# A change to a kernel

A Trainium2 kernel in Tile. Each change is traced through the code before it is run; then its result is given, and at the end why.

## The inputs

From the reference program:

~~~python
D_MODEL = 2048
BATCH = 1
SEQ = 256
DEPTH = 1
CTX_LEN = 256
GRID_W = 64
HEAD_DIM = D_MODEL // 16
N_HEADS_A = 8
N_KV_A = 2
GQA_GROUP = N_HEADS_A // N_KV_A
WINDOW = 128
BLOCK = 128
N_HEADS_B = 8
NB_ROWS = 8
NB_COLS = 16
D_FF = ((8 * D_MODEL // 3 + 255) // 256) * 256
CONV_W = 3
ROPE_BASE = 10000.0
EPS = 1e-6
NEG_INF = -1e30
W_QA = N_HEADS_A * HEAD_DIM
W_KA = N_KV_A * HEAD_DIM
W_B = N_HEADS_B * HEAD_DIM
SPLIT_WIDTHS = (W_QA, W_KA, W_KA, W_B, W_B, W_B, D_MODEL, D_MODEL)
SPLIT_POINTS = tuple(sum(SPLIT_WIDTHS[:i + 1]) for i in range(len(SPLIT_WIDTHS) - 1))
D_IN = sum(SPLIT_WIDTHS)
kernel_name = 'hybrid_dit_window_gqa_natten_convffn'
_drawn_inputs = setup_inputs
def setup_inputs(seed: int = 0) -> dict:
    key = jax.random.key(seed)
    ks = jax.random.split(key, 20)
    def nrm(k, shape, scale):
        return jax.random.normal(k, shape, jnp.float32) * scale
    def gain(k):
        return 1.0 + nrm(k, (DEPTH, D_MODEL), 0.05)
    return {
        'x': nrm(ks[0], (BATCH, SEQ, D_MODEL), 1.0),
        'c': nrm(ks[1], (BATCH, D_MODEL), 1.0),
        'ctx': nrm(ks[2], (BATCH, CTX_LEN, D_MODEL), 1.0),
        'c_ctx': nrm(ks[3], (D_MODEL,), 1.0),
        'w_mod': nrm(ks[4], (DEPTH, D_MODEL, 6 * D_MODEL), D_MODEL ** -0.5),
        'b_mod': nrm(ks[5], (DEPTH, 6 * D_MODEL), 0.01),
        'g_attn_pre': gain(ks[6]),
        'g_attn_post': gain(ks[7]),
        'g_ffn_pre': gain(ks[8]),
        'g_ffn_post': gain(ks[9]),
        'w_in': nrm(ks[10], (DEPTH, D_MODEL, D_IN), D_MODEL ** -0.5),
        'sink_a': nrm(ks[11], (DEPTH, N_HEADS_A), 1.0),
        'rpb_b': nrm(ks[12], (DEPTH, N_HEADS_B, 2 * NB_ROWS - 1, 2 * NB_COLS - 1), 0.5),
        'w_br_a': nrm(ks[13], (DEPTH, W_QA, D_MODEL), W_QA ** -0.5),
        'w_br_b': nrm(ks[14], (DEPTH, W_B, D_MODEL), W_B ** -0.5),
        'w_o': nrm(ks[15], (DEPTH, D_MODEL, D_MODEL), D_MODEL ** -0.5),
        'w_up': nrm(ks[16], (DEPTH, D_MODEL, 2 * D_FF), D_MODEL ** -0.5),
        'conv_w': nrm(ks[17], (DEPTH, CONV_W, 2 * D_FF), CONV_W ** -0.5),
        'conv_b': nrm(ks[18], (DEPTH, 2 * D_FF), 0.01),
        'w_down': nrm(ks[19], (DEPTH, D_FF, D_MODEL), D_FF ** -0.5),
    }
def setup_inputs(seed=0):
    import zlib
    import numpy as np
    out = dict(_drawn_inputs(seed))
    spreads = {}
    factors = {'b_mod': 2.933, 'sink_a': 8.0, 'conv_b': 8.0}
    for name, (base, spread) in spreads.items():
        noise = np.random.default_rng([zlib.crc32(name.encode()), seed]).standard_normal(out[name].shape)
        drawn = base * np.exp(spread * noise) if base else spread * noise
        out[name] = jnp.asarray(drawn.astype(out[name].dtype))
    for name, factor in factors.items():
        out[name] = (out[name] * factor).astype(out[name].dtype)
    return out
~~~

## The kernel

This version passes the check below. Parts that the changes do not touch are left out, as marked.

~~~python
from contextlib import ExitStack
import numpy as np
import concourse.bass as bass
import concourse.tile as tile
from concourse import mybir
from concourse._compat import with_exitstack
from concourse.masks import make_identity
F32 = mybir.dt.float32
F32R = mybir.dt.float32r
AF = mybir.ActivationFunctionType
ALU = mybir.AluOpType
P = 128
D = 2048
KT = D // P
S = 256
L = 256
T2 = S + L
HD = 128
NHA, NKVA, NHB = 8, 2, 8
GRP = NHA // NKVA
DFF = 5632
FT = DFF // P
NMOD = 96
EPS = 1e-6
NEG = -1e30
SCALE = HD ** -0.5
C_BMOD = 0
# ... lines 28 to 31 left out
C_CW = 160
C_CB = C_CW + 3 * 2 * FT
C_SINK = C_CB + 2 * FT
NCOL = C_SINK + NHA
B_V = 0
B_Q = 10
B_BR = B_Q + 16
B_WO = B_BR + 48
B_UP = B_WO + 16
B_DN = B_UP + 88
NBLK = B_DN + 44
NK1 = 6
NK2 = NKVA + NHB - NK1
ND = 4
SW = (KT - ND) * P // 4
KW = (NKVA + NHB) * P
@with_exitstack
def layer_kernel(ctx, tc, xc, xt, ccol, crow, wm_sc, wm_sd, wm_sh, wm_b, cols, wk, wkt, ws, rope, mask_a, bias_b, out):
    nc = tc.nc
    sync = nc.sync
    cp = ctx.enter_context(tc.tile_pool(name="cp", bufs=1))
    wp = ctx.enter_context(tc.tile_pool(name="wp", bufs=2))
    up = ctx.enter_context(tc.tile_pool(name="up", bufs=2))
    ps = ctx.enter_context(tc.tile_pool(name="ps", bufs=1, space=bass.MemoryType.PSUM))
    def acc(name):
        return ps.tile([P, 512], F32, tag="a", bufs=6, name=name)
    def bank(name):
        return ps.tile([P, 512], F32, tag="b", bufs=2, name=name)
    col = cp.tile([P, NCOL], F32, name="col")
    cc = cp.tile([P, KT, 32], F32, name="cc")
    ident = cp.tile([P, P], F32, name="ident")
    modx = cp.tile([P, 64], F32, name="modx")
    gcol = cp.tile([P, 2, KT], F32, name="gcol")
    bgc = cp.tile([P, KT], F32, name="bgc")
    eps = cp.tile([P, 1], F32, name="eps")
# ... lines 67 to 69 left out
    sel = cp.tile([P, 2], F32, name="sel")
    sel_ = nc.vector.tensor_reduce(
        out=sel[:], in_=ident[:].rearrange("p (j w) -> p w j", j=4)[:, 0:2, :], axis=mybir.AxisListType.X, op=ALU.add)
    c2 = col[:, C_CW : C_CW + 2 * KT].rearrange("p (k v) -> p k v", v=2)
    def warm_table(fn, nm, src):
        t = up.tile([P, 1], F32, tag="warm", bufs=1, name=f"warm_{nm}")
        return nc.scalar.activation(t[:], src, fn).ins
    cp.tile([P, 80], F32, name="rim")
# ... lines 78 to 80 left out
    x1d = tc.dram_tile([P, 2, D], F32, name="x1d")
    sild = tc.dram_tile([2 * KT, P], F32, name="sild")
    ggd = tc.dram_tile([2, KT, P], F32, name="ggd")
    shd = tc.dram_tile([2, D], F32, name="shd")
    nraw = [0]
    nmod = [0]
    def raw_block(src, shape=(P, 2048), parts=1):
        nraw[0] += 1
        r = wp.tile([P, 2048], F32, tag="raw", bufs=4, name=f"raw{nraw[0]}")
        n = int(np.prod(shape[1:]))
        v = r[:, :n]
        for q in range(0, n, n // parts):
            w = slice(q, q + n // parts) if parts > 1 else slice(None)
            sync.dma_start(out=v[:, w] if len(shape) == 2 else v.rearrange("p (a b) -> p a b", a=shape[1]), in_=src[:, w] if parts > 1 else src)
        return v
    def split(hi, lo, src, after=None):
        with ExitStack() as es:
            if after:
                es.enter_context(tc.issue_after(after[0]))
            a_ = nc.scalar.activation(hi, src, AF.Copy)
        with ExitStack() as es:
            if after:
                es.enter_context(tc.issue_after(after[1]))
            v_ = nc.vector.tensor_tensor(out=lo, in0=src, in1=hi, op=ALU.subtract)
        return a_.ins, v_.ins
    def halves(r, off, pool=None, after=None):
        n = r.shape[-1]
        b = 1 if pool else 2
        h, lo = (
            (pool or wp).tile([P, 2048 + 128], F32R, tag=f"w{q}", bufs=b, name=f"w{q}{nraw[0]}")[:, off : off + 2048]
            for q in "hl")
        for q in (slice(0, n // 2), slice(n // 2, n)):
            last[:] = split(h[:, q], lo[:, q], r[:, q], after)
        return h, lo
    srcs = [(wk[k, :, : NK1 * P], (P, NK1 * P)) for k in range(2)]
    srcs += [(wk[2 * g : 2 * g + 2, :, : NK1 * P].rearrange("k p n -> p k n"), (P, 2, NK1 * P)) for g in range(1, 8)]
    b0 = len(srcs)
    srcs += [(ws[i], (P, 2048)) for i in range(NBLK)]
    raws, parts, nblk, place, queue, last = {}, {q: None for q in range(b0)}, [b0], {}, {}, []
    def load_to(i):
        for q in range(min(i, len(srcs) - 1) + 1):
            if q not in raws:
                raws[q] = raw_block(*srcs[q])
    def split_to(i):
        load_to(i)
        for q in range(min(i, len(srcs) - 1) + 1):
            if q not in parts:
                parts[q] = halves(raws[q], 8 if q - b0 < B_Q else 0, place.get(q), queue.get(q))
    def block(ahead=2, split=True):
        i = nblk[0]
        nblk[0] += 1
        split_to(i + 1 if split else i)
        load_to(i + ahead)
        return parts[i]
    def mm2(pt, wh, wl, act, k0, n, kk0, first, last, step=P, off=0):
        for i in range(n):
            a = act[:, kk0 + i]
            w = slice((k0 + i) * step + off, (k0 + i) * step + off + P)
            nc.tensor.matmul(pt[:, :], wh[:, w], a, start=first and i == 0, stop=False, skip_group_check=True)
            nc.tensor.matmul(pt[:, :S], wl[:, w], a[:, 0], start=False, stop=last and i == n - 1, skip_group_check=True)
    def add_halves(out_, pt, nm):
        t = up.tile([P, S], F32, tag="half", bufs=2, name=f"half_{nm}")
        a_ = nc.scalar.activation(t[:], pt[:, S:], AF.Copy)
        v_ = nc.vector.tensor_tensor(out=out_, in0=pt[:, :S], in1=t[:], op=ALU.add)
        return a_.ins, v_.ins
    def rstd_of(pt, dst):
        nc.scalar.activation(dst, pt, AF.Sqrt, scale=1.0 / D, bias=eps[:, 0:1])
        return nc.vector.reciprocal(dst, dst).ins
    held, mod_end = [], [48]
    def load_mod():
        if nmod[0] + len(held) < mod_end[0]:
            held.append(raw_block(wm_b[nmod[0] + len(held)]))
    def mods(n, row, ahead=1):
        for _ in range(min(n, mod_end[0] - nmod[0])):
            if not held:
                load_mod()
            r = held.pop(0)
            j = nmod[0]
            nmod[0] += 1
            if ahead:
                load_mod()
            nc.vector.scalar_tensor_tensor(
                out=r, in0=r, scalar=1.0, in1=row, op0=ALU.mult, op1=ALU.mult, accum_out=modx[:, j : j + 1])
    def silu_row(pool, tag="crb", bufs=1, v=0, like=F32):
        r = pool.tile([P, D + (0 if like == F32 else 128)], like, tag=tag, bufs=bufs, name=f"crb{v}_{nmod[0]}")
        r = r if like == F32 else r[:, :D].bitcast(F32)
        sync.dma_start(out=r, in_=sild[v * KT : v * KT + KT].rearrange("a b -> (a b)").partition_broadcast(P))
        return r
    def gain_cols(i, j0, g0, pool):
        g = pool.tile([P, 120], F32, tag="gr", bufs=1, name=f"gr{i}")[:, :KT]
        nc.vector.tensor_tensor(
            out=g, in0=modx[:, j0 : j0 + KT], in1=col[:, C_BMOD + 32 + j0 : C_BMOD + 32 + j0 + KT], op=ALU.add)
        nc.vector.tensor_tensor(out=g, in0=g, in1=col[:, g0 : g0 + KT], op=ALU.mult)
        return g
    def gain_dram(i, g):
        pt = bank(f"ptg{i}")
        nc.tensor.transpose(pt[:KT, :P], g, ident[:])
        e = up.tile([P, P], F32, tag="half", bufs=2, name=f"ge{i}")
        nc.scalar.activation(e[:KT, :], pt[:KT, :P], AF.Copy)
        sync.dma_start(out=ggd[i], in_=e[:KT, :])
    def gain_row(i, dst):
        sync.dma_start(out=dst, in_=ggd[i].rearrange("a b -> (a b)").partition_broadcast(P))
    def keep_busy(n, nm, pt=None):
        pt = bank(f"busy_{nm}") if pt is None else pt
        for _ in range(n):
            p_ = nc.tensor.matmul(pt[:, :P], ident[:], ident[:], start=True, stop=True)
        return p_.ins
    zs = ExitStack()
    with ExitStack() as mx:
        hp = mx.enter_context(tc.tile_pool(name="hp", bufs=1))
        hh = hp.tile([P, 2, KT, 2, S], F32R, name="h")
        hx, hc = hh[:, 0], hh[:, 1]
        room = hc.rearrange("p k a s -> p (k a s)")
        ap = mx.enter_context(tc.tile_pool(name="ap", bufs=1))
        kT = ap.tile([P, NKVA + NHB, T2], F32, name="kT")
        with ExitStack() as at:
            ones = kT[:, 0, :P]
            nc.gpsimd.memset(ones, 1.0)
            def rope_of(t, which, nm):
                tr = up.tile([P, S], F32, tag="half", bufs=2, name=f"tr_{nm}")
                for a, b in ((0, 64), (64, 0)):
                    nc.scalar.activation(tr[a : a + 64, :], t[b : b + 64, :], AF.Copy)
                nc.vector.tensor_tensor(out=t, in0=t, in1=rp[which][:, 0], op=ALU.mult)
                nc.vector.tensor_tensor(out=tr[:], in0=tr[:], in1=rp[which][:, 1], op=ALU.mult)
                nc.vector.tensor_tensor(out=t, in0=t, in1=tr[:], op=ALU.add)
            kv = at.enter_context(ExitStack())
            st = kv.enter_context(ExitStack())
            hcp = st.enter_context(tc.tile_pool(name="hcp", bufs=1))
            shc = hcp.tile([P, 2, KT], F32, name="shc")
            sp = st.enter_context(tc.tile_pool(name="sp", bufs=1, side="right"))
            xn = sp.tile([P, KT, T2], F32, name="xn")
            ssq = sp.tile([P, T2], F32, tag="ssq", bufs=1, name="ssq")
            Gc = sp.tile([P, KT, 2], F32, name="Gc")
            sh0 = sp.tile([P, ND, 2], F32, name="sh0")
            rsc = {}
            def load_sc(k):
                if k < KT:
                    rsc[k] = raw_block(wm_sc[k], parts=1 if k else 2)
            def load_xn(k, n=2):
                if k < KT:
                    sync.dma_start(out=xn[:, k : k + n], in_=xc[:, k : k + n])
# ... lines 222 to 236 left out
            def narrow(k, n):
                pm = bank(f"pm{k}")
                for t in range(n):
                    for q in range(KT):
                        j = q % 4
                        nc.tensor.matmul(
                            pm[32 * j : 32 * j + 32, t * P : t * P + P], cc[:, q, :], rsc[k + t][:, q * P : q * P + P],
                            start=q < 4, stop=q >= KT - 4, skip_group_check=True)
                return pm
            def evacuated(k, n, pm):
                ev = up.tile([P, 2 * P], F32, tag="half", bufs=2, name=f"ev{k}")
                with ExitStack() as es:
                    if k == KT - 2:
                        es.enter_context(tc.issue_after(done_u[k][0]))
                    e_ = nc.scalar.activation(ev[:, : n * P], pm[:, : n * P], AF.Copy)
                if k < 5:
                    queue[k] = (e_.ins, e_.ins)
                return ev
            def scale_of(k, n, ev):
# ... lines 256 to 279 left out
                return a_.ins, v_.ins
            def first_low(after):
                for v in range(2):
                    with tc.issue_after(after):
                        v_ = nc.vector.scalar_tensor_tensor(
                            out=hh[:, v, 0, 1], in0=xn[:, 0, v * S : v * S + S], scalar=Gc[:, 0, v : v + 1], in1=hh[:, v, 0, 0],
                            op0=ALU.mult, op1=ALU.subtract)
                queue[0, 4 * P] = (done[0], v_.ins)
            sq_ = []
            def squares(k, after, behind=None):
                sq = sp.tile([P, 2, T2], F32, tag="sq", bufs=2, name=f"sq{k}")
                with tc.issue_after(after):
                    sq_[:] = [nc.scalar.activation(sq[:], xn[:, k : k + 2], AF.Square).ins]
                if k:
                    with ExitStack() as es:
                        if behind:
                            es.enter_context(tc.issue_after(behind))
                        nc.vector.tensor_tensor(out=sq[:, 0], in0=sq[:, 0], in1=sq[:, 1], op=ALU.add)
                    return nc.vector.tensor_tensor(out=ssq[:], in0=ssq[:], in1=sq[:, 0], op=ALU.add).ins
                return nc.vector.tensor_tensor(out=ssq[:], in0=sq[:, 0], in1=sq[:, 1], op=ALU.add).ins
            ru = {}
            def load_unit(u):
                if u < KT + KT // 2:
                    ru[u] = sp.tile([P, 2, T2], F32, tag="sq", bufs=2, name=f"ru{u}").rearrange("p a b -> p (a b)")
                    k = 2 * (u - KT)
                    sync.dma_start(
                        out=ru[u].rearrange("p (a b) -> p a b", a=2),
                        in_=wk[k : k + 2, :, NK1 * P :].rearrange("k p n -> p k n"))
            done_u = {}
            def unit(u):
# ... lines 310 to 314 left out
                h = wp.tile([P, 2048 + 128], F32R, tag="wh", bufs=2, name=f"ku{u}")[:, 8:]
# ... lines 316 to 324 left out
            def load_sd(t):
                if t < ND:
                    rsd[t] = sp.tile([P, D], F32, tag="sd", bufs=1, name=f"sd{t}")
                    sync.dma_start(out=rsd[t], in_=wm_sd[t])
            def dot(after=None):
                t, v = divmod(ndot[0], 2)
                ndot[0] += 1
# ... lines 332 to 341 left out
                return d_
            def keys(pk, wh, wl, o, k, part=slice(0, 3)):
                w = slice(o, o + P)
                for a, wt in ((0, wh), (0, wl), (1, wh))[part]:
                    nc.tensor.matmul(
                        pk[:], wt[:, w], hh[:, :, k, a], start=k == 0 and a == 0 and wt is wh,
                        stop=k == KT - 1 and a == 1)
# ... lines 349 to 355 left out
            for k in range(KT):
# ... lines 357 to 365 left out
                if k == 2:
                    cr = sp.tile([P, D], F32, tag="sd", bufs=1, name="cr")[: 2 * KT, :P]
# ... lines 368 to 389 left out
                for i in range(NK1):
# ... lines 391 to 414 left out
                    if k == KT - 3 and i == 3:
                        pss = bank("pss")
                        nc.tensor.matmul(pss[:], ones, ssq[:], start=True, stop=True)
                        rs = sp.tile([P, T2], F32, tag="ssq", bufs=1, name="rs")
# ... lines 419 to 422 left out
            def whole(k):
                for v in range(2):
                    h_, x_, s_ = hh[:, v, k], xn[:, k, v * S : v * S + S], shc[:, v, k : k + 1]
                    nc.scalar.activation(h_[:, 0], x_, AF.Identity, bias=s_)
                    nc.vector.scalar_tensor_tensor(
                        out=h_[:, 1], in0=x_, scalar=s_, in1=h_[:, 0], op0=ALU.add, op1=ALU.subtract)
# ... lines 429 to 431 left out
            for k in range(KT):
# ... lines 433 to 458 left out
                for i in range(k % 4 == 1, NK2):
                    keys(pk[i], *units[KT + k // 2], (k % 2) * NK2 * P + i * P, k)
                    if k == KT - 2 and i < 2:
# ... lines 462 to 464 left out
                        ev = up.tile([P, 2 * P], F32, tag="half", bufs=2, name=f"evsh{i}")
# ... lines 466 to 476 left out
                    if k == KT - 1 and i == 2:
                        pt = bank("ptsd")
                        nc.tensor.transpose(pt[: 2 * KT, :P], shc[:].rearrange("p a b -> p (a b)"), ident[:])
                        ev = up.tile([P, 2 * P], F32, tag="half", bufs=2, name="evsd")
# ... lines 481 to 489 left out
            vp = at.enter_context(tc.tile_pool(name="vp", bufs=1, side="right"))
            vv = vp.tile([P, 4, 1280], F32, name="vv")
            rowp = mx.enter_context(tc.tile_pool(name="rowp", bufs=1))
            cbp = kv.enter_context(tc.tile_pool(name="cbp", bufs=1))
            rp = [(vp, cbp)[i].tile([P, 2, S], F32, name=f"rp{i}") for i in range(2)]
# ... lines 495 to 497 left out
            for v in range(2):
                shr.append((cbp, rowp)[v].tile([P, D], F32, tag="row", name=f"shr{v}"))
                sync.dma_start(out=shr[v], in_=shd[v].partition_broadcast(P))
            junk = cbp.tile([P, D], F32, name="junk")
            kb = cbp.tile([P, NKVA + NHB, 2], F32, name="kb")
# ... lines 503 to 505 left out
            def key_bias(i):
                for v in range(2):
                    o_ = slice(v * S, v * S + S)
                    nc.scalar.activation(kT[:, i, o_], kT[:, i, o_], AF.Identity, bias=kb[:, i, v : v + 1])
                if i >= NHB:
                    rope_of(kT[:, i, :S], 1, f"k{i}")
# ... lines 512 to 551 left out
            bzp = at.enter_context(tc.tile_pool(name="bzp", bufs=1, side="right"))
            bz = bzp.tile([P, 5, S], F32, name="bz")
            sync.dma_start(out=bz[:, 0:2], in_=bias_b[0])
            nc.gpsimd.memset(bz[:, 4], 0.0)
            gq = mx.enter_context(tc.tile_pool(name="gq", bufs=3))
            sgs = {}
            order = [*range(NHA, NHA + NHB), *range(NHA)]
            def ob(hd):
                p = order.index(hd)
                return kT[:, p % NHB, p // NHB * S : p // NHB * S + S]
            at2 = at.enter_context(tc.tile_pool(name="at2", bufs=2, side="right"))
            def gate_done(j, i):
                def f(pg):
                    g = gq.tile([P, S], F32, tag=f"g{i}", name=f"g{j}_{i}")
                    add_halves(g[:], pg, f"g{j}_{i}")
                    sgs[j, i] = g
                return f
            qs, ra = {}, {}
            def q_split(hd, t):
                o = 4 * T2 + order.index(hd) % 3 * T2
                qs[hd] = room[:, o : o + T2].rearrange("p (a s) -> p a s", a=2)
                split(qs[hd][:, 0], qs[hd][:, 1], t)
            def q_rope(hd):
                if hd < NHA:
                    t = ra.pop(hd)
                    rope_of(t[:], 0, f"q{hd}")
                    q_split(hd, t[:])
            def q_done(hd):
                def f(pq):
                    qt_ = at2.tile([P, S], F32, tag="rq", bufs=1, name=f"rq{hd}")
                    if hd < NHA:
                        ra[hd] = qt_
                        add_halves(qt_[:], pq, f"q{hd}")
                    else:
                        t = up.tile([P, S], F32, tag="half", name=f"qb{hd}")
                        nc.scalar.activation(t[:], pq[:, S:], AF.Copy, scale=SCALE)
                        nc.vector.scalar_tensor_tensor(
                            out=qt_[:], in0=pq[:, :S], scalar=SCALE, in1=t[:], op0=ALU.mult, op1=ALU.add)
                        q_split(hd, qt_[:])
# ... lines 591 to 593 left out
            def fill(half):
                if half == 0:
                    n = len(todo)
                    if not n:
                        return
                    cur[:] = [block(2), acc(f"pq{n}"), todo.pop(0)]
                if cur:
                    (wh, wl), pq, done = cur
                    mm2(pq, wh, wl, hx, 8 * half, 8, 8 * half, half == 0, half == 1)
                    if half == 1:
                        done(pq)
                        cur.clear()
            pTs, sms, ks, vs = {}, {}, {}, {}
            def keys_of(hd):
                i = NHB + hd // GRP if hd < NHA else hd - NHA
                if i not in ks:
                    o = [(len(ks) % 2 * 2 + q) * T2 for q in range(2)]
                    ks[i] = [room[:, q : q + T2] for q in o]
                    split(*ks[i], kT[:, i], last)
                return ks[i]
            def vals_of(hd):
                i = hd // GRP if hd < NHA else 2 + hd - NHA
                if i not in vs:
                    o = [(12 + len(vs) % 2 * 2 + q) * T2 - 8 for q in range(2)]
                    vs[i] = [room[:, q : q + T2].rearrange("p (b d) -> p b d", b=4) for q in o]
                    split(*vs[i], vv[:, :, i * P : i * P + P], last)
                return vs[i]
            def scores(hd):
# ... lines 622 to 627 left out
                st_ = at2.tile([P, 2, 4], F32, tag="st", bufs=3, name=f"st{hd}")
                for qt in range(2):
# ... lines 630 to 633 left out
                    sm = sms[hd, qt] = at2.tile([P, T2], F32, tag="sm", bufs=4, name=f"sm{hd}_{qt}")
# ... lines 635 to 646 left out
            def transposes(hd):
                pT = pTs[hd] = room[:, 7 * T2 : 11 * T2].rearrange("p (b a s) -> p b a s", b=4, a=2)
                for qt in range(2):
                    pt = bank(f"pt{hd}_{qt}")
                    for b in range(4):
                        nc.tensor.transpose(pt[:, b * P : b * P + P], sms[hd, qt][:, b * P : b * P + P], ident[:])
                    cs = slice(qt * P, qt * P + P)
                    split(pT[:, :, 0, cs], pT[:, :, 1, cs], pt[:].rearrange("p (b q) -> p b q", b=4))
            def values(hd):
                vh, vl = vals_of(hd)
                po = acc(f"po{hd}")
                for b in range(4):
                    for q, (v_, a) in enumerate(((vh, 0), (vh, 1), (vl, 0))):
                        nc.tensor.matmul(
                            po[:, :S], v_[:, b], pTs[hd][:, b, a], start=b == 0 and q == 0, stop=b == 3 and q == 2)
                nc.scalar.activation(ob(hd), po[:, :S], AF.Copy)
            NH = NHA + NHB
# ... lines 664 to 689 left out
        zp = zs.enter_context(tc.tile_pool(name="zp", bufs=1, side="right"))
        zz = zp.tile([P, KT, 2, S], F32R, name="zz")
        br = zs.enter_context(ExitStack())
        gp = br.enter_context(tc.tile_pool(name="gp", bufs=2, side="right"))
        crb = crb[0]
        oab = hc
        def gate(j, i):
            wh, wl = block()
            pg = acc(f"pg{j}_{i}")
            mm2(pg, wh, wl, hx, 0, KT, 0, True, True)
            mods(1, crb[:])
            gate_done(j, i)(pg)
            nc.scalar.activation(sgs[j, i][:], sgs[j, i][:], AF.Sigmoid)
        for j in range(KT):
# ... lines 704 to 720 left out
            for i in range(2):
                pb = acc(f"pb{j}_{i}")
                mm2(pb, wh, wl, oab, i * 8, 8, i * 8, True, True)
                t = gp.tile([P, S], F32, tag="bt", name=f"bt{j}_{i}")
# ... lines 725 to 729 left out
    final = []
    def norm_gain(act, nk, yg, grow, ss, nm, lead, done, extra=None):
        for c in range(4):
            py = [acc(f"py_{nm}{c}_{t}") for t in range(2)]
            cs = slice(c * 512, c * 512 + 512)
            def part(wts, g, t):
                wh, wl = wts
                for kk in range(4):
                    k = 4 * g + kk
                    w = slice(kk * 512, kk * 512 + 512)
                    for q, (a, wt) in enumerate(((0, wh), (1, wh), (0, wl))):
                        p_ = nc.tensor.matmul(
                            py[t][:], act[:, k, a, t * P : t * P + P], wt[:, w],
                            start=k == 0 and q == 0, stop=k == nk - 1 and q == 2)
                final[:] = [p_.ins]
            def close(t, after=None):
                with ExitStack() as es:
                    if after:
                        es.enter_context(tc.issue_after(after))
                    nc.scalar.activation(yg[:, t, cs], py[t][:], AF.Square, accum_out=ss[:, t, c : c + 1])
                nc.vector.tensor_tensor(out=yg[:, t, cs], in0=py[t][:], in1=grow[:, cs], op=ALU.mult)
            n = nk // 4
            for g in range(n if c < 3 else n - lead):
                wts = block(3)
                for t in range(2):
                    part(wts, g, t)
                if extra:
                    extra(c, g)
            if c < 3:
                for t in range(2):
                    close(t)
                if c == 1:
                    warm_table(AF.Sqrt, nm, ss[:, 0, 0:1])
            else:
                wts, after = [], None
                for g in range(n - lead, n):
                    wts.append(block(3))
                    part(wts[-1], g, 0)
                for t in range(2):
                    if t:
                        for i, g in enumerate(range(n - lead, n)):
                            part(wts[i], g, 1)
                    close(t, after)
                    after = done(t)
        return after
    def rstd_tok(ss, r):
        nc.vector.tensor_reduce(out=r, in_=ss[:, :3], axis=mybir.AxisListType.X, op=ALU.add)
        nc.vector.tensor_scalar(out=r, in0=r, scalar1=1.0 / D, scalar2=EPS, op0=ALU.mult, op1=ALU.add)
        a_ = nc.scalar.activation(r, ss[:, 3:4], AF.Sqrt, scale=1.0 / D, bias=r)
        v_ = nc.vector.reciprocal(r, r)
        return a_.ins, v_.ins
    hs = ctx.enter_context(ExitStack())
    h2p = hs.enter_context(tc.tile_pool(name="h2p", bufs=1))
    h2 = h2p.tile([P, KT, 2, S], F32R, name="h2")
    with ExitStack() as ys:
        yp = ys.enter_context(tc.tile_pool(name="yp", bufs=1))
        x1 = yp.tile([P, 2, D], F32, name="x1")
        def beside(c, g):
            if g == 2 and c in (1, 2):
                sync.dma_start(out=x1[:, c - 1], in_=xt[:, c - 1])
            if c < 3 and g:
                mods(1, crb[:], (c, g) != (2, 3))
            if (c, g) == (2, 3):
                nc.vector.tensor_tensor(
                    out=modx[:, 16:48], in0=modx[:, 16:48], in1=col[:, C_BMOD + 48 : C_BMOD + 80], op=ALU.add)
                nc.vector.scalar_tensor_tensor(
                    out=gcol[:, 1, :], in0=modx[:, 32:48], scalar=1.0, in1=col[:, C_GPRE2 : C_GPRE2 + KT],
                    op0=ALU.add, op1=ALU.mult)
        yg = yp.tile([P, 2, D], F32, name="yg")
        grow = yp.tile([P, D], F32, name="grow")
        ss = yp.tile([P, 2, 2, 4], F32, name="ss")
        r = yp.tile([P, 2, 52], F32, name="r")
        crb = silu_row(yp)
# ... lines 803 to 805 left out
        def diagonal(n, t):
            dg[n] = yp.tile([P, P], F32, name=f"dg{n}")
            return nc.scalar.activation(dg[n][:], ident[:], AF.Copy, scale=r[:, n, t : t + 1]).ins
        def scaled(t, c0, c1, act=False):
            cs, r_ = slice(c0 * P, c1 * P), r[:, 1, t : t + 1]
            if act:
                return nc.scalar.activation(yg[:, t, cs], x1[:, t, cs], AF.Copy, scale=r_).ins
            return nc.vector.tensor_scalar(out=yg[:, t, cs], in0=x1[:, t, cs], scalar1=r_, scalar2=None, op0=ALU.mult).ins
# ... lines 814 to 851 left out
        ptx, behind = {}, []
        def turn(b, ts, js=None):
            if b not in ptx:
                ptx[b] = (acc if b % 2 else bank)(f"ptx{b}")
            for t in ts:
                for f, j in enumerate(group[b]):
                    if js and j not in js:
                        continue
                    d = ptx[b][:, f * S + t * P : f * S + t * P + P]
                    if t == 0 and b < 4:
                        nc.tensor.matmul(d, x1[:, t, j * P : j * P + P], dg[1][:], start=True, stop=True)
                    else:
                        nc.tensor.transpose(d, yg[:, t, j * P : j * P + P], ident[:])
        def split_h2(b):
            with ExitStack() as es:
                for i_ in behind:
                    es.enter_context(tc.issue_after(i_))
                behind[:] = split_tiles(b)
            return behind
        def split_tiles(b):
            for f, j in enumerate(group[b]):
                g_, s_ = gcol[:, 1, j : j + 1], modx[:, 16 + j : 17 + j]
                px = ptx[b][:, f * S : f * S + S]
                t_ = up.tile([P, S], F32, tag="half", bufs=2, name=f"h2t{j}")
# ... lines 876 to 884 left out
            return a_.ins, v_.ins
        def first_pairs(k, part=0):
            for i in range(4):
                w = slice(k % 4 * 512 + i * P, k % 4 * 512 + i * P + P)
                if part == 0:
                    mm2(pu[i], wh, wl, h2, k % 4, 1, k, False, k == KT - 1, step=512, off=i * P)
                elif part == 1:
                    for q, wt in enumerate((wh, wl)):
                        nc.tensor.matmul(pu[i][:, :S], wt[:, w], h2[:, k, 0], start=q == 0, stop=False, skip_group_check=True)
                else:
                    nc.tensor.matmul(pu[i][:, S:], wh[:, w], h2[:, k, 1], start=False, stop=False, skip_group_check=True)
        wh, wl = parts[nblk[0]]
        with tc.issue_after(p_), tc.manual_schedule(engines={mybir.EngineType.PE}):
# ... lines 898 to 914 left out
            first_pairs(0, 2)
            queue[nblk[0] + 1] = split_h2(2)[:]
            block(3)
            behind[:] = last
            turn(3, (1,))
            first_pairs(1)
            split_h2(3)
            with tc.issue_after(behind[0]):
                behind[0] = scaled(0, 12, 16, True)
            with tc.issue_after(behind[1]):
                behind[1] = scaled(1, 12, 16)
            for k in range(2, KT):
                if k % 4 == 0:
                    wh, wl = parts[nblk[0]]
                b = {5: 4, 7: 5, 8: 6, 10: 7, 12: 8}.get(k)
                if b:
                    turn(b, (0, 1))
                    split_h2(b)
                    if b % 2 == 0:
                        queue[nblk[0] + 1] = behind[:]
                        block(3)
                first_pairs(k)
            for q in range(2):
                sync.dma_start(out=x1d[:, q], in_=x1[:, q])
    fp = ctx.enter_context(tc.tile_pool(name="fp", bufs=1, side="right"))
    cv = hs.enter_context(tc.tile_pool(name="cv", bufs=2))
    crb = silu_row(cv)
    mod_end[0] = 64
    ff = fp.tile([P, FT, 2, S], F32R, name="ff")
    def evac(pu, f):
        u = cv.tile([P, S], F32, tag="u", name=f"u{f}")
        return u, add_halves(u[:], pu, f"u{f}")
    def conv(u, f, i):
        a = cv.tile([P, S], F32, tag=f"a{i}", name=f"a{f}")
        cw = [col[:, C_CW + 3 * f + q : C_CW + 3 * f + q + 1] for q in range(3)]
        nc.scalar.activation(a[:], u[:], AF.Identity, scale=cw[1], bias=col[:, C_CB + f : C_CB + f + 1])
        nc.vector.scalar_tensor_tensor(
            out=a[:, 1:], in0=u[:, : S - 1], scalar=cw[0], in1=a[:, 1:], op0=ALU.mult, op1=ALU.add)
        nc.vector.scalar_tensor_tensor(
            out=a[:, : S - 1], in0=u[:, 1:], scalar=cw[2], in1=a[:, : S - 1], op0=ALU.mult, op1=ALU.add)
        return a
    def gate(j, a, g):
        nc.scalar.activation(g[:], g[:], AF.Silu)
        nc.vector.tensor_tensor(out=a[:], in0=a[:], in1=g[:], op=ALU.mult)
        split(ff[:, j, 0], ff[:, j, 1], a[:])
    def early(j):
        gate(j, *(conv(evac(pu[2 * j + i], j + i * FT)[0], j + i * FT, i) for i in range(2)))
    late, p, aa = [lambda: early(0), lambda: late.append(lambda: early(1))], None, {}
    for j in range(2, FT + 1):
        for i in range(2):
            now, late = late, []
            if p is not None:
                j_, i_ = (j, 0) if i else (j - 1, 1)
                f = j_ + i_ * FT
                u, queue[nblk[0] + 1] = evac(p, f)
                def rest(u=u, f=f, j=j_, i=i_):
                    aa[j, i] = conv(u, f, i)
                    if i:
                        late.append(lambda: gate(j, aa.pop((j, 0)), aa.pop((j, 1))))
                now.append(rest)
            if j < FT:
                wh, wl = block(3)
            with tc.issue_after(last[0]), tc.issue_after(last[1]):
                for fn in now:
                    fn()
                mods(i if j % 2 == 0 and j > 3 else 0, crb[:])
                if (j, i) == (40, 0):
                    gr = gain_cols(1, 48, C_GPOST2, cv)
            if j == 43 and i == 0:
                gain_dram(1, gr)
            if j < FT:
                p = acc(f"pu{j}_{i}")
                mm2(p, wh, wl, h2, 0, KT, 0, True, True)
            else:
                p = None
    hs.close()
    yp = ctx.enter_context(tc.tile_pool(name="yp2", bufs=1))
    x1 = yp.tile([P, 2, D], F32, name="x1b")
    sync.dma_start(out=x1, in_=x1d)
    yg = yp.tile([P, 2, D], F32, name="yg2")
    grow = yp.tile([P, D], F32, name="grow2")
    ss = yp.tile([P, 2, 4], F32, name="ss_2")
    r = yp.tile([P, 2], F32, name="r_2")
    gain_row(1, grow)
    def finish(t):
        rstd_tok(ss[:, t], r[:, t : t + 1])
        for c in range(4):
            cs = slice(c * 512, c * 512 + 512)
            nc.vector.scalar_tensor_tensor(
                out=x1[:, t, cs], in0=yg[:, t, cs], scalar=r[:, t : t + 1], in1=x1[:, t, cs],
                op0=ALU.mult, op1=ALU.add)
            (sync if c % 2 else nc.scalar).dma_start(out=out[:, t, cs], in_=x1[:, t, cs])
    norm_gain(ff, FT, yg, grow, ss, "d", 2, finish)
def _constants():
    half = HD // 2
    n = half // 2
    inv = (np.float32(10000.0) ** (-np.arange(n, dtype=np.float32) / np.float32(n))).astype(np.float32)
    t = np.arange(S)
    cos, sin = np.empty((HD, S), np.float32), np.empty((HD, S), np.float32)
    for a, pos in ((0, t // 64), (half, t % 64)):
        ang = inv[:, None] * pos.astype(np.float32)[None, :]
        for b, sgn in ((0, -1.0), (n, 1.0)):
            cos[a + b : a + b + n] = np.cos(ang)
            sin[a + b : a + b + n] = sgn * np.sin(ang)
    sc = np.float32(SCALE)
    perm = np.concatenate([np.arange(n) + o for o in (0, half, n, half + n)])
    rope = np.ascontiguousarray(np.stack([cos * sc, sin * sc, cos, sin], axis=1)[perm]).astype(np.float32)
    q, k = np.arange(S)[:, None], np.arange(S)[None, :]
    m = np.where(np.abs(k - q) <= 128, 0.0, NEG).astype(np.float32)
    mask = np.ascontiguousarray(m.reshape(2, P, S).transpose(1, 0, 2))
    qr, qc, kr, kc = q // 64, q % 64, k // 64, k % 64
    dr = kr - qr + 7
    dc = np.clip(kc - qc, -15, 15) + 15
    st = np.clip(qc - 8, 0, 48)
    ok = (kc >= st) & (kc < st + 16)
    return rope, perm, mask, dr, dc, ok
_INS = ["xc", "xt", "ccol", "crow", "wm_sc", "wm_sd", "wm_sh", "wm_b", "cols", "wk", "wkt", "ws", "rope", "mask_a", "bias_b"]
def _layout(x, c, ctx, c_ctx, w_mod, b_mod, g_attn_pre, g_attn_post, g_ffn_pre, g_ffn_post,
            w_in, sink_a, rpb_b, w_br_a, w_br_b, w_o, w_up, conv_w, conv_b, w_down):
    f = lambda a: np.asarray(a)
    x, ctx, w_mod, w_in = f(x)[0], f(ctx)[0], f(w_mod)[0], f(w_in)[0]
    rope, perm, mask, dr, dc, ok = _constants()
    def feat(a):
        return a.T.reshape(KT, P, -1).transpose(1, 0, 2)
    def cols_of(v):
        return v.reshape(-1, P).T
    def units(w):
        k, n = w.shape
        return w.reshape(k // P, P, n // P, P).transpose(2, 1, 0, 3)
# ... lines 1044 to 1057 left out
        axis=1)
    ws = np.empty((NBLK, P, 2048), w_in.dtype)
    qa, ka, va, qb, kb, vb, ga, gb = np.split(w_in, np.cumsum([1024, 256, 256, 1024, 1024, 1024, 2048])[:7], axis=1)
    qa, ka = (a.reshape(D, -1, HD)[:, :, perm].reshape(D, -1) for a in (qa, ka))
    flat = lambda a: a.reshape(-1, P, 2048)
    o["wk"] = np.concatenate([kb, ka], axis=1).reshape(KT, P, KW)
    o["wkt"] = np.concatenate([kb, ka], axis=1).T.reshape(NKVA + NHB, P, D)
    def slabs(w, n):
        k = 2048 // n
        return w.reshape(-1, k, P, w.shape[1] // n, n).transpose(3, 0, 2, 1, 4).reshape(-1, P, 2048)
    v = np.concatenate([va, vb], axis=1)
    ws[B_V : B_V + 8] = slabs(v[:, :1024], 512)
    ws[B_V + 8 : B_Q] = slabs(v[:, 1024:], 256)
    ws[B_Q : B_Q + 8] = flat(units(qb))
    ws[B_Q + 8 : B_BR] = flat(units(qa))
    gates = np.stack([flat(units(ga)), flat(units(gb))], axis=1)
    branch = np.concatenate(
        [units(f(w_br_a)[0]).reshape(KT, P, 1024), units(f(w_br_b)[0]).reshape(KT, P, 1024)], axis=2)
    ws[B_BR : B_BR + 4] = gates[:2].reshape(4, P, 2048)
    ws[B_BR + 4 : B_BR + 6] = gates[2]
    br = ws[B_BR + 6 : B_WO - 3].reshape(KT - 3, 3, P, 2048)
    br[:, 0] = branch[:-3]
    br[:, 1:] = gates[3:]
    ws[B_WO - 3 : B_WO] = branch[-3:]
    ws[B_WO:B_UP] = slabs(f(w_o)[0], 512)
    wu = f(w_up)[0]
    first = np.concatenate([wu[:, i * P + q * DFF : i * P + q * DFF + P] for i in range(2) for q in range(2)], axis=1)
    ws[B_UP : B_UP + 4] = slabs(first, 512)
    u = flat(units(wu))
    ws[B_UP + 4 : B_DN : 2] = u[2:FT]
    ws[B_UP + 5 : B_DN : 2] = u[FT + 2 :]
    ws[B_DN:] = slabs(f(w_down)[0], 512)
    o["ws"] = ws
    o["rope"], o["mask_a"] = rope, mask
    bias = np.where(ok[None], f(rpb_b)[0][:, dr, dc], np.float32(NEG)).astype(np.float32)
    o["bias_b"] = bias.reshape(NHB, 2, P, S).transpose(0, 2, 1, 3)
    return {k: np.ascontiguousarray(o[k]) for k in _INS}
def kernel(**inputs):
    import concourse.bacc as _bacc
    import concourse.tile as _tile
    from concourse import mybir as _mybir
    from concourse.bass_utils import run_bass_kernel_spmd as _run
    nc = _bacc.Bacc("TRN2", target_bir_lowering=False, num_devices=1, dynamic_dma_scratch_size=2048)
    laid = _layout(**inputs)
    arrays, args = {}, []
    for name in _INS:
        a = laid[name]
        arrays[f"in_{name}_dram"] = a
        args.append(nc.dram_tensor(f"in_{name}_dram", a.shape, _mybir.dt.from_np(a.dtype), kind="ExternalInput").ap())
    args.append(nc.dram_tensor("out_0_dram", (P, 2, D), _mybir.dt.from_np(np.dtype("float32")), kind="ExternalOutput").ap())
    with _tile.TileContext(nc) as tc:
        layer_kernel(tc, *args)
    r = _run(nc, [arrays], core_ids=[0])
    got = r.results[0]["out_0_dram"]
    return np.ascontiguousarray(got.transpose(1, 0, 2).reshape(1, S, D))
~~~

## The check

Each version is built for the chip and then run in the instruction-level simulator with its race detector on. The run must end, and the outputs must be finite and agree with the reference within bounds. A version can fail by a data race, a semaphore race, a deadlock, NaN or inf, wrong values, a read of memory that it has not written, or a refusal by the build. The simulator fills memory that was never written with NaN and refuses most reads of bytes that still belong to an earlier tile. Tile gives a tile its slot at its first write; tiles of one tag take their slots in the order in which the code first writes them, while other ready work may be reordered; a deadlock over slots is found when the kernel is built.

## Change 1, to the kernel above

~~~diff
--- before.py
+++ after.py
@@ -45,6 +45,12 @@
 ND = 4
 SW = (KT - ND) * P // 4
 KW = (NKVA + NHB) * P
+J0, NS = 28, 6
+SEQ = "DSDDSDDSDDSDDSDDSDDDDD"
+def direct_tile(j):
+    return j if j < J0 else j - 2 * NS
+def is_folded(j):
+    return J0 <= j < J0 + 2 * NS
 @with_exitstack
 def layer_kernel(ctx, tc, xc, xt, ccol, crow, wm_sc, wm_sd, wm_sh, wm_b, cols, wk, wkt, ws, rope, mask_a, bias_b, out):
     nc = tc.nc
@@ -121,11 +127,28 @@
         for q in range(min(i, len(srcs) - 1) + 1):
             if q not in raws:
                 raws[q] = raw_block(*srcs[q])
+    folding = []
+    def folded(r):
+        sl = [slice(i * 512, i * 512 + 512) for i in range(4)]
+        h, lo = (
+            wp.tile([P, 2048 + 128], F32R, tag=f"w{q}", bufs=2, name=f"w{q}{nraw[0]}")[:, :2048] for q in "hl")
+        th, tl = (folding[0].tile([P, 2048], F32R, tag=f"t{q}", bufs=1, name=f"t{q}{nraw[0]}") for q in "hl")
+        for q in (sl[1], slice(1024, 2048)):
+            split(h[:, q], lo[:, q], r[:, q])
+        for o, a, b, op in ((2, 2, 0, ALU.subtract), (0, 0, 1, ALU.subtract), (1, 2, 1, ALU.add), (3, 3, 1, ALU.subtract)):
+            nc.vector.tensor_tensor(out=r[:, sl[o]], in0=r[:, sl[a]], in1=r[:, sl[b]], op=op)
+        for q in (slice(0, 1024), slice(1024, 2048)):
+            split(th[:, q], tl[:, q], r[:, q])
+        return (h, lo), (th, tl)
     def split_to(i):
         load_to(i)
         for q in range(min(i, len(srcs) - 1) + 1):
             if q not in parts:
-                parts[q] = halves(raws[q], 8 if q - b0 < B_Q else 0, place.get(q), queue.get(q))
+                d = q - b0 - B_DN
+                if d >= 0 and SEQ[d % len(SEQ)] == "S":
+                    parts[q] = folded(raws[q])
+                else:
+                    parts[q] = halves(raws[q], 8 if q - b0 < B_Q else 0, place.get(q), queue.get(q))
     def block(ahead=2, split=True):
         i = nblk[0]
         nblk[0] += 1
@@ -938,14 +961,16 @@
                 sync.dma_start(out=x1d[:, q], in_=x1[:, q])
     fp = ctx.enter_context(tc.tile_pool(name="fp", bufs=1, side="right"))
     cv = hs.enter_context(tc.tile_pool(name="cv", bufs=2))
-    crb = silu_row(cv)
     mod_end[0] = 64
-    ff = fp.tile([P, FT, 2, S], F32R, name="ff")
+    fs = fp.tile([P, NS, 2, 7, P], F32R, name="fs")
+    ff = fp.tile([P, FT - 2 * NS, 2, S], F32R, name="ff")
+    crb = ff[:, FT - 2 * NS - 4 :].rearrange("p k a s -> p (k a s)").bitcast(F32)
+    sync.dma_start(out=crb, in_=sild[0:KT].rearrange("a b -> (a b)").partition_broadcast(P))
     def evac(pu, f):
         u = cv.tile([P, S], F32, tag="u", name=f"u{f}")
         return u, add_halves(u[:], pu, f"u{f}")
     def conv(u, f, i):
-        a = cv.tile([P, S], F32, tag=f"a{i}", name=f"a{f}")
+        a = cv.tile([P, S], F32, tag=f"a{i}", bufs=3 - i, name=f"a{f}")
         cw = [col[:, C_CW + 3 * f + q : C_CW + 3 * f + q + 1] for q in range(3)]
         nc.scalar.activation(a[:], u[:], AF.Identity, scale=cw[1], bias=col[:, C_CB + f : C_CB + f + 1])
         nc.vector.scalar_tensor_tensor(
@@ -956,7 +981,26 @@
     def gate(j, a, g):
         nc.scalar.activation(g[:], g[:], AF.Silu)
         nc.vector.tensor_tensor(out=a[:], in0=a[:], in1=g[:], op=ALU.mult)
-        split(ff[:, j, 0], ff[:, j, 1], a[:])
+        if not is_folded(j):
+            d = direct_tile(j)
+            split(ff[:, d, 0], ff[:, d, 1], a[:])
+            return
+        p, odd = divmod(j - J0, 2)
+        w = (1 + odd) * P
+        hi, lo = (fs[:, p, q].rearrange("p i t -> p (i t)") for q in range(2))
+        split(hi[:, odd * P : odd * P + w], lo[:, odd * P : odd * P + w], a[:, :w])
+        if not odd:
+            first[:] = [a]
+            return
+        a0, a1 = first[0][:, :P], first[0][:, P:]
+        t = cv.tile([P, 4 * P], F32, tag="st", bufs=1, name=f"st{p}")
+        t_ = [t[:, i * P : i * P + P] for i in range(4)]
+        for o, x, y, op in (
+            (t_[2], a0, a1, ALU.subtract), (t_[0], a1, a[:, P:], ALU.add), (t_[1], t_[0], a0, ALU.subtract),
+            (t_[3], a[:, :P], t_[1], ALU.subtract)):
+            nc.vector.tensor_tensor(out=o, in0=x, in1=y, op=op)
+        split(hi[:, 3 * P :], lo[:, 3 * P :], t[:])
+    first = []
     def early(j):
         gate(j, *(conv(evac(pu[2 * j + i], j + i * FT)[0], j + i * FT, i) for i in range(2)))
     late, p, aa = [lambda: early(0), lambda: late.append(lambda: early(1))], None, {}
@@ -977,7 +1021,7 @@
             with tc.issue_after(last[0]), tc.issue_after(last[1]):
                 for fn in now:
                     fn()
-                mods(i if j % 2 == 0 and j > 3 else 0, crb[:])
+                mods(i if j % 2 == 0 and j > 3 else 0, crb)
                 if (j, i) == (40, 0):
                     gr = gain_cols(1, 48, C_GPOST2, cv)
             if j == 43 and i == 0:
@@ -989,22 +1033,106 @@
                 p = None
     hs.close()
     yp = ctx.enter_context(tc.tile_pool(name="yp2", bufs=1))
-    x1 = yp.tile([P, 2, D], F32, name="x1b")
-    sync.dma_start(out=x1, in_=x1d)
-    yg = yp.tile([P, 2, D], F32, name="yg2")
-    grow = yp.tile([P, D], F32, name="grow2")
     ss = yp.tile([P, 2, 4], F32, name="ss_2")
     r = yp.tile([P, 2], F32, name="r_2")
-    gain_row(1, grow)
+    yp.tile([P, 110], F32, name="rim2")
+    folding.append(yp)
+    x1 = fs[:].rearrange("p k a i t -> p (k a i t)")[:, : 2 * D].bitcast(F32).rearrange("p (a d) -> p a d", a=2)
     def finish(t):
         rstd_tok(ss[:, t], r[:, t : t + 1])
         for c in range(4):
             cs = slice(c * 512, c * 512 + 512)
             nc.vector.scalar_tensor_tensor(
-                out=x1[:, t, cs], in0=yg[:, t, cs], scalar=r[:, t : t + 1], in1=x1[:, t, cs],
+                out=yg[:, t, cs], in0=yg[:, t, cs], scalar=r[:, t : t + 1], in1=x1[:, t, cs],
                 op0=ALU.mult, op1=ALU.add)
-            (sync if c % 2 else nc.scalar).dma_start(out=out[:, t, cs], in_=x1[:, t, cs])
-    norm_gain(ff, FT, yg, grow, ss, "d", 2, finish)
+            (sync if c % 2 else nc.scalar).dma_start(out=out[:, t, cs], in_=yg[:, t, cs])
+    first_wts = block(3)
+    yg = yp.tile([P, 2, D], F32, name="yg2")
+    grow = yp.tile([P, D], F32, name="grow2")
+    gain_row(1, grow)
+    down = [j for j in range(FT) if not is_folded(j)]
+    for h in range(2):
+        c0, c1 = 2 * h, 2 * h + 1
+        cs = [slice(c * 512, c * 512 + 512) for c in (c0, c1)]
+        C = {(t, 0): acc(f"c{c0}_{t}") for t in range(2)}
+        X = {1: bank(f"x{h}1"), 6: bank(f"x{h}6"), 5: acc(f"x{h}5"), 7: acc(f"x{h}7")}
+        C.update({(t, 1): acc(f"c{c1}_{t}") for t in range(2)})
+        begun = set()
+        def product(pt, a, wh, wl, w, k, stop=False):
+            for q, (i, wt) in enumerate(((0, wh), (1, wh), (0, wl))):
+                nc.tensor.matmul(
+                    pt[:], a(i), wt[:, w], start=k not in begun, stop=stop and q == 2, skip_group_check=True)
+                begun.add(k)
+        def direct(wts, g, c, t):
+            for kk in range(4):
+                j = direct_tile(down[4 * g + kk])
+                product(
+                    C[t, c], lambda i: ff[:, j, i, t * P : t * P + P], *wts, slice(kk * 512, kk * 512 + 512), (t, c),
+                    stop=g == 7 and kk == 3)
+        def fold(wts, p):
+            (wh, wl), (th, tl) = wts
+            sl = [slice(i * 512, i * 512 + 512) for i in range(4)]
+            A = lambda n: lambda i: fs[:, p, i, n]
+            end = p == NS - 1
+            product(X[1], A(0), wh, wl, sl[1], 1, end)
+            product(C[0, 0], A(1), wh, wl, sl[3], (0, 0))
+            product(C[0, 1], A(6), wh, wl, sl[2], (0, 1))
+            product(X[5], A(3), th, tl, sl[0], 5, end)
+            product(X[6], A(4), th, tl, sl[1], 6, end)
+            product(X[7], A(5), th, tl, sl[2], 7, end)
+            product(C[1, 0], A(2), th, tl, sl[3], (1, 0))
+        def add(out_, a, b):
+            nc.vector.tensor_tensor(out=out_, in0=a, in1=b, op=ALU.add)
+        def close(t, c, part, after=None):
+            y = yg[:, t, cs[c]]
+            if part:
+                add(y, C[t, c][:], y)
+            with ExitStack() as es:
+                if after:
+                    es.enter_context(tc.issue_after(after))
+                nc.scalar.activation(
+                    C[t, c][:] if part else y, y if part else C[t, c][:], AF.Square, accum_out=ss[:, t, c0 + c : c0 + c + 1])
+            nc.vector.tensor_tensor(out=y, in0=y if part else C[t, c][:], in1=grow[:, cs[c]], op=ALU.mult)
+        def sums_1():
+            nc.scalar.activation(yg[:, 0, cs[0]], X[1][:], AF.Copy)
+            add(yg[:, 1, cs[1]], X[6][:], yg[:, 0, cs[0]])
+            add(yg[:, 1, cs[0]], X[7][:], yg[:, 1, cs[1]])
+        def sums_2():
+            add(yg[:, 0, cs[1]], X[5][:], yg[:, 1, cs[1]])
+            add(yg[:, 1, cs[1]], X[5][:], yg[:, 1, cs[0]])
+        late, d, f, lead = [], 0, 0, 2 * h
+        for n, kind in enumerate(SEQ[: len(SEQ) - lead]):
+            wts = first_wts if h == n == 0 else block(3)
+            if late:
+                late.pop(0)()
+            if kind == "S":
+                fold(wts, f)
+                f += 1
+                if f == NS:
+                    late = [sums_1, sums_2, lambda: close(0, 0, True), lambda: close(1, 0, True)]
+                    if h:
+                        sync.dma_start(out=x1, in_=x1d)
+                        late[2:] = [lambda: (close(0, 0, True), add(C[1, 1][:], C[1, 1][:], yg[:, 1, cs[1]]), close(1, 0, True))]
+            else:
+                for t in range(2):
+                    direct(wts, d % 8, d // 8, t)
+                d += 1
+            if h and n == 4:
+                warm_table(AF.Sqrt, "d", ss[:, 0, 0:1])
+        if h == 0:
+            for t in range(2):
+                close(t, 1, True)
+        else:
+            wts, after = [], None
+            for g in range(8 - lead, 8):
+                wts.append(block(3))
+                direct(wts[-1], g, 1, 0)
+            for t in range(2):
+                if t:
+                    for i, g in enumerate(range(8 - lead, 8)):
+                        direct(wts[i], g, 1, 1)
+                close(t, 1, t == 0, after)
+                after = finish(t)
 def _constants():
     half = HD // 2
     n = half // 2
@@ -1086,7 +1214,18 @@
     u = flat(units(wu))
     ws[B_UP + 4 : B_DN : 2] = u[2:FT]
     ws[B_UP + 5 : B_DN : 2] = u[FT + 2 :]
-    ws[B_DN:] = slabs(f(w_down)[0], 512)
+    wd = f(w_down)[0].reshape(FT, P, D)
+    down = [j for j in range(FT) if not is_folded(j)]
+    d = slabs(wd[down].reshape(-1, D), 512).reshape(2, 16, P, 2048)
+    for h in range(2):
+        n, g = iter(range(16)), iter(range(NS))
+        for i, kind in enumerate(SEQ):
+            if kind == "D":
+                ws[B_DN + h * len(SEQ) + i] = d[h, next(n)]
+            else:
+                j = J0 + 2 * next(g)
+                a, b = (wd[k][:, h * 1024 : h * 1024 + 1024].reshape(P, 2, 512) for k in (j, j + 1))
+                ws[B_DN + h * len(SEQ) + i] = np.concatenate([a[:, 1], a[:, 0], b[:, 1], b[:, 0]], axis=1)
     o["ws"] = ws
     o["rope"], o["mask_a"] = rope, mask
     bias = np.where(ok[None], f(rpb_b)[0][:, dr, dc], np.float32(NEG)).astype(np.float32)
~~~

### Trace

1. Hunks in the diff's order.
 - Constants: `J0, NS = 28, 6`, `SEQ`, `direct_tile`, `is_folded`.
 - `folded`: tags `wh`/`wl` (2 slots), new tags `th`/`tl` (1 slot) in `folding[0]`, raw tile rewritten in place; `split_to` selects it.
 - FFN buffers: `fs` [P,6,2,7,P], `ff` cut to 32 tiles, `crb` laid over `ff[:, 28:]`, `a0` to 3 slots.
 - `gate`: `fs` writes, `st` tile (1 slot), list `first`.
 - `mods(..., crb)`: a plain AP.
 - Down projection: new loops, six `a` banks and two `b` banks per half, `x1` over `fs`, output from `yg`.
 - `_layout`: order of the down blocks.

2. Block count. `SEQ` has S at 1, 4, 7, 10, 13, 16 and D elsewhere: length 22, 6 S and 16 D. Two halves give 44, equal to `NBLK = B_DN + 44`. D blocks per half are 8 groups × 2 columns over `len(down)` = 32 tiles. `slabs` puts the column first, so `d[h]` holds column 2h groups 0..7, then 2h+1. The kernel's `direct(wts, d % 8, d // 8, t)` reads that order.

3. Activation algebra. For even j, `w` = P and slot 0 gets tokens 0..127 of j (A11). For odd j, slots 1 and 2 get A12 and A22. `t_[0]` = A21+A22 (S1), `t_[1]` = S1−A11 (S2), `t_[2]` = A11−A21 (S3), `t_[3]` = A12−S2 (S4). They land in slots 3, 4, 5, 6 through `hi[:, 3 * P :]`, 512 columns on each side.

4. Weight algebra. `_layout` packs [B12, B11, B22, B21]. The in-place ops run in order: sl2 = B22−B12 (T3); sl0 = B12−B11 (T1); sl1 = T3+B11 (T2); sl3 = B21−T2 (−T4). Does sl3 need the old sl1? T4 is T2−B21, so the new one is wanted. The raw parts `h` are split before these writes; Tile orders the writes behind those reads. `h[:, sl[0]]` is never written, but `fold` reads `wh`/`wl` only at sl[1], sl[2] and sl[3].

5. Products: X1 = A11·B11, C00 += A12·B21, C01 += S4·B22, X5 = S1·T1, X6 = S2·T2, X7 = S3·T3, C10 += A22·(−T4). `sums_1` leaves U2 = P1+P6 in `yg[:,1,cs1]` and U3 = U2+P7 in `yg[:,1,cs0]`. `sums_2` puts U4 = U2+P5 into `yg[:,0,cs1]`, then U3+P5 into `yg[:,1,cs1]`, after U2's last read. These are the four Winograd outputs, and the signs agree.

6. PSUM start flags. Each tile is a full 2 KiB bank, and `begun` gives `start` once per bank. C00 and C10 start at n=0, C01 in the fold at n=1, C11 at n=12 (d=8). Folds at n=13 and n=16 still add to C00 after its `stop` at d=7 (n=11). Does that break? The Trainium skill's PSUM page says `last_mm` has no observable effect, and `skip_group_check=True` is passed. In the passing `mm2`, columns `S:` are read without any `stop` on their last writer.

7. The seeded bank. In half 1, `add(C[1, 1][:], C[1, 1][:], yg[:, 1, cs[1]])` runs at n=19, and matmuls d=13 and groups 6 and 7 follow into that bank. The PSUM page says VectorE writes leave the bits alone and a later flagless matmul accumulates where the bit is set. C11's bits were set from n=12 over all 512 columns and 128 partitions. One input is PSUM, one SBUF, and the output is fp32: legal. Tile orders matmul, add, matmul on the shared tile. The final `close(1, 1, False)` therefore does not add U7 twice.

8. Trip ends. Half 0: the sixth fold is at n=16, `late` pops at 17, 18, 19, 20, then `close(t, 1, True)`. Half 1: `SEQ[:20]` gives 14 D; the three late entries pop at 17, 18, 19; groups 6 and 7 of column 1 remain, which `range(8 - lead, 8)` takes. Blocks used: 22 + 20 + 2 = 44. `ss` columns 0..3 are all written before `rstd_tok`.

9. Slots. Half 0 holds six `a` and two `b` tiles, exactly the buffers. All their readers are emitted before half 1's first matmul, so its tiles wait only on earlier code. `folded` for S at n=4 is emitted in `block` at n=3, after the fold at n=1, so single-slot `th` waits on emitted PE work. At the tail, the block for group 6 splits group 7, and the last `block` splits nothing: two `wh` tiles live. The last up block splits `SEQ[0]` = D, and `folding.append(yp)` precedes `first_wts = block(3)`, which splits the first S.

10. `first[0]`. Gate J runs in the iteration after its second conv, before conv J+1 of side 0. When gate J+1 reads A of J, only J and J+1 hold `a0` slots; three exist. The `st` tile frees after its split.

11. `crb` over `ff[:, 28:32]`: 4·512 = 2048 elements, the full row. Its first writer is the new DMA. Does any gate overwrite it before `mods` finishes? Tile 28 is written by gate 40. `gain_cols` at (40, 0) already needs columns 48 to 63, the last of the 64, so `mods` is finished; after that `mod_end[0] - nmod[0]` is zero. The write-after-read on `ff` is tracked.

12. `x1` over `fs`: 4096 of 10752 elements. Its DMA is emitted after the sixth fold of half 1, the last reader of `fs`, so it waits on PE. `finish` reads it later. The output is now written in place in `yg`, and the store follows that write. `yg` parts are each written before they are read.

13. Space in bytes. FFN phase: printed `cp` 5472, `wp` 32768+34816, `up` 2080, `h2` 32768, `cv` 2048+3072+2048+480+2048 = 9696, `fp` 43008+65536 = 108544; total 226144. With the scratch at 2048, about 227,200 remains, about 1,000 spare. Final phase: 5472+67584+2080+108544 = 183680, plus `yp2` 32+32+448+16384+16384+8192 = 41472, total 225152. Lines 67–69 and 78–80 are left out and could add something; the printed sum fits both times. This margin is the thinnest place.

14. Names. `p` inside `gate` is local. The kernel's `first` exists before any call, and `first` in `_layout` belongs to another function. Lambdas in `late` run inside their own half, so late binding of `C`, `cs` and `yg` is harmless. `last` is not refreshed by `folded`, but no down line reads it except through `halves`, which writes it.

15. Weighing. No fault was reached. The riskiest new access is the VectorE add into open C11, closed by `begun` having started that bank at n=12 and by the written-bits rule. The residual doubt is the narrow SBUF margin with a few unseen lines. The forecast is a pass.

Verdict before the run: it passes the check (chance of passing: 83 in 100).

### Result

The version passed the check.

## Why change 1 passed

A near version read memory that it had not written, or went out of bounds:

~~~text
RuntimeError: Attempt to read data for sbuf tensor ss_2_11808 (id: 1269) accessed memory that's potentially conflicting with
  - h2_6462 (line 806, id: 635)
~~~

From that version to this one:

~~~diff
--- before.py
+++ after.py
@@ -1118,5 +1118,5 @@
                     direct(wts, d % 8, d // 8, t)
                 d += 1
-            if h == 0 and n == 4:
+            if h and n == 4:
                 warm_table(AF.Sqrt, "d", ss[:, 0, 0:1])
         if h == 0:
~~~

The easiest place to break is the table preload, `warm_table(AF.Sqrt, "d", ss[:, 0, 0:1])`, whose source must already hold data. `ss` belongs to `yp2`, opened after `hs.close()`, and nothing fills it in advance: column 0 of token block 0 is first written through `accum_out` in `close(0, 0, True)`. In half 0 the sixth fold is at n=16, and `late` then pops `sums_1` at 17, `sums_2` at 18 and that close at 19.

The passing line `if h and n == 4:` emits the read in half 1, after that write, and Tile makes the activation wait for it. The near version had `if h == 0 and n == 4:`, so the read came before any write of `ss`. The message names the tensor read, `ss_2_11808`, and the bytes' earlier holder, `h2_6462`, the tile released by `hs.close()`. The rule is the check's: most reads of bytes that still belong to an earlier tile are refused.

The original `norm_gain` preloaded at `c == 1`, after column 0 was closed. The warm output is read by no printed line, so on a chip the near version's read would likely be harmless (not run).

The trace in hindsight. Steps 2 to 8 carried the forecast: the block order, the Winograd signs and the open-bank add all recount. Step 8 has the pops at 17 to 20 needed to place the first `ss` write, but tests it only against `rstd_tok`; no step looks at `warm_table`, and step 15 names the C11 add as riskiest, so the access that broke the near version was missed. Step 13 recounts to 226144 and 225152 bytes, yet rests partly on left-out lines; the pass settles that the space suffices. The simulator also accepted the VectorE add between the matmuls into C11, all issued with `skip_group_check=True`.

To carry over. When a rewrite reorders a loop and postpones its column closes, check that a table-warming activation's source is already written at its new place, even if the warming result is unused.
